# A change to a kernel

A Trainium2 kernel in Tile. Each change is traced through the code before it is run; then its result is given, and at the end why.

## The inputs

From the reference program:

~~~python
D_MODEL = 1024
BATCH = 1
SEQ = 512
DEPTH = 1
DEC_BATCH = 1
DEC_SEQ = 1024
PAST_LEN = 128
MLA_HEADS = 8
QK_NOPE = 128
QK_ROPE = 64
QK_HEAD = QK_NOPE + QK_ROPE
V_HEAD = 128
Q_LORA = 384
KV_LORA = 256
MLA_WIDTH = MLA_HEADS * V_HEAD
ROPE_THETA = 10000.0
Q_BLOCK = 128
SSM_EXPAND = 2
SSM_INNER = SSM_EXPAND * D_MODEL
SSM_HEADDIM = 64
SSM_HEADS = SSM_INNER // SSM_HEADDIM
SSM_GROUPS = 4
SSM_STATE = 128
SSM_CONV_DIM = SSM_INNER + 2 * SSM_GROUPS * SSM_STATE
CONV_WIDTH = 5
CHUNK = 128
EPS = 1e-6
IN_SIZES = (Q_LORA, KV_LORA, QK_ROPE, MLA_WIDTH,
            SSM_INNER, SSM_CONV_DIM, SSM_HEADS, SSM_HEADS,
            D_MODEL, D_MODEL)
N_IN = Q_LORA + KV_LORA + QK_ROPE + MLA_WIDTH + SSM_INNER + SSM_CONV_DIM + 2 * SSM_HEADS + 2 * D_MODEL
kernel_name = 'hybrid_mla_ssd_gated_encoder'
~~~

The reference program's inputs, by name, type and shape:

~~~text
x_prompt: float32 [1, 512, 1024]
x_sample: float32 [1, 1024, 1024]
c_prompt: float32 [1, 1024]
c_sample: float32 [1, 1024]
norm_g: float32 [1, 1024]
w_ada: float32 [1, 1024, 3072]
b_ada: float32 [1, 3072]
w_in: float32 [1, 1024, 8960]
q_a_norm: float32 [1, 384]
w_q_up: float32 [1, 384, 1536]
kv_a_norm: float32 [1, 256]
w_kv_up: float32 [1, 256, 2048]
q_norm: float32 [1, 192]
k_norm: float32 [1, 192]
w_proj_a: float32 [1, 1024, 1024]
conv_w: float32 [1, 5, 3072]
conv_b: float32 [1, 3072]
dt_bias_f: float32 [1, 32]
dt_bias_b: float32 [1, 32]
a_log_f: float32 [1, 32]
a_log_b: float32 [1, 32]
d_f: float32 [1, 32]
d_b: float32 [1, 32]
ssm_norm: float32 [1, 2048]
w_proj_b: float32 [1, 2048, 1024]
w_out: float32 [1, 1024, 1024]
~~~

## The kernel

This version passes the check below. Parts that the changes do not touch are left out, as marked.

~~~python
from itertools import chain
import numpy as np
import concourse.bass as bass
import concourse.tile as tile
from concourse import bacc as _bacc, mybir
from concourse.bass_utils import run_bass_kernel_spmd
F32 = mybir.dt.float32
F32R = mybir.dt.float32r
U8 = mybir.dt.uint8
AF = mybir.ActivationFunctionType
ALU = mybir.AluOpType
AX = mybir.AxisListType
PSUM = bass.MemoryType.PSUM
DRAM = bass.MemoryType.DRAM
P = 128
T = 1536
W = 512
NW = 3
DM = 1024
KD = 8
H = 8
NOPE = 128
ROPE = 64
QH = 192
G = 4
E = 8
HH = 2
PPB = 10
RP = 0
RM0, RM1 = 0.45, 0.45
LAG = 1
SBB = 2
GI = 2
STG = 3
KRB = 2
ASC = 0.85
PHB = 3
VLAG = 2
ABB = 4
HLEAD = 2
SLAG = 0
XPB = 1
T1B = 1
TMPB = 1
STB = 1
MODV = ["ABABABAB"] * 3
NV = (0, 1)
LXQ = "s"
ORDER = "a0 l0 n0 l1 m00 a1 n1 w l2 m01 m10 b00 b10 m11 n2 b01 b11 m20 m21 b02 b12"
POOLSUB = ()
HEAD = 0
PEND = 0
NSTEP = 1
NY = 1
cuts = (1, 7, 14, 21, 28)
EBB = 2
WV = "SAV"
SB0 = 1
XDP = (0, 0, 0, 0, 0)
COFF = 3
DOFF = 3
# ... lines 62 to 64 left out
KSB = 2
GTB = 1
NCH = 12
EPS = 1e-6
SEQS = ((0, 512), (512, 1024))
COLS = {}
_off = 0
for _n, _c in (("norm_g", 8), ("b_ada", 24), ("q_a", 3), ("kv_a", 2), ("conv_b", 24), ("conv_w", 120),
               ("ssm_norm", 16), ("d_f", 16), ("d_b", 16), ("qn", 1), ("kn", 1)):
    COLS[_n] = (_off, _c)
    _off += _c
NCOLS = _off
BLK_KRDT = 5
BLK_GATE = 6
BLK_Z = 14
BLK_XS = 30
BLK_B = 46
BLK_C = 50
BLK_GA = 54
BLK_GB = 62
NBLK = 70
def _body(nc, tc, A, O):
    V, S, GP, PE = nc.vector, nc.scalar, nc.gpsimd, nc.tensor
    pools = []
    def pool(name, bufs=1, space=None, side="left"):
        cm = tc.tile_pool(name=name, bufs=bufs, side=side) if space is None else tc.tile_pool(name=name, bufs=bufs, space=space)
        p = cm.__enter__()
        pools.append((name, cm))
        return p
    def close(*names):
        for name in names:
            i = max(i for i, (n, _) in enumerate(pools) if n == name)
            pools.pop(i)[1].__exit__(None, None, None)
    def r32(ap):
        return ap.bitcast(F32)
    def sub(out, a, b):
        V.tensor_tensor(out, a, b, op=ALU.subtract)
    def mm3(out, ah, al, bh, bl, first, last):
        PE.matmul(out, lhsT=ah, rhs=bh, start=first, stop=False)
        PE.matmul(out, lhsT=ah, rhs=bl, start=False, stop=False)
        PE.matmul(out, lhsT=al, rhs=bh, start=False, stop=last)
    def rstd(out, ss, n):
        S.activation(out, ss, AF.Ln, bias=epsc, scale=1.0 / n)
        S.activation(out, out, AF.Exp, scale=-0.5)
    const = pool("const")
    dram = pool("dram", space=DRAM)
    cols = const.tile([P, NCOLS], F32, name="cols")
    nc.sync.dma_start(out=cols, in_=A["cols"])
    rows = const.tile([P, 256], F32, name="rows")
    nc.sync.dma_start(out=rows, in_=A["rows"].partition_broadcast(P))
    cmat = const.tile([P, 5, P], F32, name="cmat")
    nc.sync.dma_start(out=cmat, in_=A["cmat"])
    maskb = const.tile([P, P], U8, name="maskb")
    ident, triF, triB, selL, selF = (cmat[:, i, :] for i in range(5))
    V.tensor_scalar(maskb, triF, -1.0, 1.0, op0=ALU.mult, op1=ALU.add)
    ones = const.tile([P, P], F32, name="ones")
    V.memset(ones, 1.0)
    epsc = const.tile([P, 1], F32, name="epsc")
    V.memset(epsc, EPS)
    half = const.tile([P, 8], F32, name="half")
    V.memset(half, -0.5)
    neg = const.tile([P, 8], F32, name="neg")
    V.memset(neg, -1.0)
    def col(name, i=0, n=1):
        o = COLS[name][0] + i
        return cols[:, o:o + n]
    cT = const.tile([P, KD, 2], F32, name="cT")
    nc.sync.dma_start(out=cT, in_=A["cT"])
    sc = const.tile([P, KD, 2], F32, name="sc")
    V.tensor_scalar(cT, cT, 0.5, None, op0=ALU.mult)
    S.activation(sc, cT, AF.Tanh)
    V.scalar_tensor_tensor(sc, sc, 1.0, cT, op0=ALU.add, op1=ALU.mult)
    cwh = const.tile([P, 144], F32, name="cwh")
    V.tensor_scalar(cwh, cols[:, COLS["conv_b"][0]:COLS["conv_b"][0] + 144], 0.5, None, op0=ALU.mult)
    dsum = const.tile([P, 16], F32, name="dsum")
    V.tensor_tensor(dsum, col("d_f", 0, 16), col("d_b", 0, 16), op=ALU.add)
    gqk = const.tile([P, 1], F32, name="gqk")
    V.tensor_tensor(gqk, col("qn"), col("kn"), op=ALU.mult)
    mod = const.tile([P, 2, KD, 2], F32, name="mod")
    gate = const.tile([P, KD, 2], F32, name="gate")
    qcT = [[dram.tile([P, W], F32, name=f"qcT{i}_{w}") for w in range(NW)] for i in range(5)]
    qnT = [[dram.tile([P, W], F32, name=f"qnT{i}_{w}") for w in range(NW)] for i in range(5)]
    krD = dram.tile([P, NCH, ROPE], F32, name="krD")
    sgA = [[dram.tile([P, W], F32, name=f"sgA{i}_{w}") for w in range(NW)] for i in range(8)]
    tga = [[dram.tile([P, W], F32, name=f"tga{i}_{w}") for w in range(NW)] for i in range(8)]
    tgb = [[dram.tile([P, W], F32, name=f"tgb{i}_{w}") for w in range(NW)] for i in range(8)]
    rsD = [[dram.tile([W], F32, name=f"rsD{i}_{w}") for w in range(NW)] for i in range(8)]
    aT = [[dram.tile([P, W], F32, name=f"aT{i}_{w}") for w in range(NW)] for i in range(8)]
    yT = [[dram.tile([P, W], F32, name=f"yT{i}_{w}") for w in range(NW)] for i in range(16)]
    arD = [dram.tile([64, P], F32, name=f"arD{c}") for c in range(NCH)]
    dtD = dram.tile([P, 4, 2, G, NCH * E], F32, name="dtD")
    xbD = [[dram.tile([P, W + P], F32, name=f"xbD{g}_{c}") for c in range(NCH)] for g in range(G)]
    sbD = [[dram.tile([P, W], F32, name=f"sbD{g}_{c}") for c in range(NCH)] for g in range(G)]
    scH = const.tile([P, KD, 2], F32R, name="scH")
    scL = const.tile([P, KD, 2], F32R, name="scL")
    V.tensor_copy(scH, sc)
    sub(scL, sc, r32(scH))
    hp = pool("hT")
    hH = [hp.tile([P, KD, W], F32R, name=f"hH{w}") for w in range(NW)]
    hL = [hp.tile([P, KD, W], F32R, name=f"hL{w}") for w in range(NW)]
    wp = pool("wp")
    mmp = pool("mmp", bufs=3, space=PSUM)
    smp = pool("smp", bufs=3, space=PSUM)
    pre0 = pool("pre")
    kd = pre0.tile([P, T], F32, name="kd", bufs=1)
    p0 = pool("p0")
    xts = []
    def load_x(w):
        xt = p0.tile([P, KD, W], F32, name="xt", bufs=3)
        for q in range(2):
            dict(s=nc.sync, a=nc.scalar, g=nc.gpsimd)[LXQ].dma_start(out=xt[:, 4 * q:4 * q + 4, :], in_=A["xT"][w, :, 4 * q:4 * q + 4, :])
        xts.append(xt)
    def norm_x(w):
        xt = xts[w]
        ss = p0.tile([P, W], F32, name="ss", bufs=2)
        eng = V if w in NV else GP
        for k in range(KD):
            if k == 0:
                S.activation(ss, xt[:, k, :], AF.Square)
            else:
                sq = p0.tile([P, W], F32, name="sq", bufs=3)
                S.activation(sq, xt[:, k, :], AF.Square)
                eng.tensor_tensor(ss, ss, sq, op=ALU.add)
        ps = smp.tile([P, W], F32, name="sm")
        PE.matmul(ps, lhsT=ones, rhs=ss, start=True, stop=True)
        rs = p0.tile([P, W], F32, name="rs", bufs=1)
        rstd(rs, ps, DM)
        V.tensor_tensor(xt, xt, rs.unsqueeze(1).broadcast_to([P, KD, W]), op=ALU.mult)
    def ada(hf):
        pss = [mmp.tile([2, W], F32, name="mm") for _ in range(2)]
        for k in range(KD):
            for j in range(2):
                o = (8 * j + 4 * hf) * P
                wa = p0.tile([P, W], F32, name="wa", bufs=8)
                nc.sync.dma_start(out=wa, in_=A["w_ada"][k, :, o:o + W])
                PE.matmul(pss[j], lhsT=sc[:, k, :], rhs=wa, start=k == 0, stop=k == KD - 1)
        pt = smp.tile([P, 2, 4, 2], F32, name="sm")
        for j in range(2):
            row = p0.tile([P, W], F32, name="row", bufs=1)
            S.copy(row[:2], pss[j])
            for m in range(4):
                PE.transpose(out=pt[:, j, m, :], in_=row[:2, m * P:(m + 1) * P], identity=ident[:2, :2])
        kk = slice(4 * hf, 4 * hf + 4)
        b4 = lambda name, i: col(name, i + 4 * hf, 4).unsqueeze(2).broadcast_to([P, 4, 2])
        V.tensor_tensor(mod[:, 1, kk], pt[:, 1], b4("b_ada", 8), op=ALU.add)
        V.scalar_tensor_tensor(mod[:, 1, kk], mod[:, 1, kk], 1.0, b4("norm_g", 0), op0=ALU.add, op1=ALU.mult)
        V.tensor_tensor(mod[:, 0, kk], pt[:, 0], b4("b_ada", 0), op=ALU.add)
    def modulate(w, hf):
        xt = xts[w]
        s = 0 if w == 0 else 1
        for k in range(4 * hf, 4 * hf + 4):
            if MODV[w][k] == "A":
                S.activation(xt[:, k, :], xt[:, k, :], AF.Identity, bias=mod[:, 0, k, s:s + 1], scale=mod[:, 1, k, s:s + 1])
                V.tensor_copy(hH[w][:, k, :], xt[:, k, :])
            else:
                V.tensor_scalar(xt[:, k, :], xt[:, k, :], mod[:, 1, k, s:s + 1], mod[:, 0, k, s:s + 1], op0=ALU.mult, op1=ALU.add)
                S.copy(hH[w][:, k, :], xt[:, k, :])
            (GP if (w, k) in POOLSUB else V).tensor_tensor(hL[w][:, k, :], xt[:, k, :], r32(hH[w][:, k, :]), op=ALU.subtract)
    def wsplit(src):
        ws = wp.tile([P, 4, P], F32, name="ws", bufs=2)
        nc.sync.dma_start(out=ws, in_=src)
        a = wp.tile([P, 4, P], F32R, name="wh", bufs=3)
        b = wp.tile([P, 4, P], F32R, name="wl", bufs=3)
        S.copy(a, ws)
        sub(b, ws, r32(a))
        return a, b
    wA = wB = None
    def ahead():
        nonlocal wA, wB
        wA = list(zip(*(wsplit(A["w_in"][BLK_KRDT, hf]) for hf in range(2))))
        wB = []
        for hf in range(2):
            ws = wp.tile([P, 4, P], F32, name="ws", bufs=2)
            nc.sync.dma_start(out=ws, in_=A["w_in"][0, hf])
            a, b = (p0.tile([P, W], F32, name="wa", bufs=8).bitcast(F32R).rearrange("p (k c) -> p k c", k=4) for _ in range(2))
            S.copy(a, ws)
            sub(b, ws, r32(a))
            wB.append((a, b))
        wB = list(zip(*wB))
    def begin(q, w):
        wh, wl = (wA, wB)[q]
        ps = mmp.tile([P, W], F32, name="mm")
        for k in range(KD):
            mm3(ps, wh[k // 4][:, k % 4, :], wl[k // 4][:, k % 4, :], hH[w][:, k, :], hL[w][:, k, :], k == 0, k == KD - 1)
        if q == 0:
            S.copy(kd[:, w * W:(w + 1) * W], ps)
        else:
            t = pre0.tile([P, W], F32, name="ft", bufs=2)
            S.copy(t, ps)
            nc.sync.dma_start(out=qcT[0][w], in_=t)
    for op in ORDER.split():
        dict(l=load_x, n=norm_x, a=ada, m=modulate, w=ahead, b=begin)[op[0]](*map(int, op[1:]))
    close("p0")
    yp = pool("yp", bufs=2, space=PSUM)
    p1 = pool("p1")
    pS = pool("pb", side="right")
    def wblock(blk):
        return zip(*(wsplit(A["w_in"][blk, hf]) for hf in range(2)))
    def gate_ada(q):
        ps = smp.tile([2, W], F32, name="sm")
        for k in range(KD):
            wa = p1.tile([P, W], F32, name="raw0", bufs=1)
            nc.sync.dma_start(out=wa, in_=A["w_ada"][k, :, 16 * P + q * W:16 * P + (q + 1) * W])
            hl = p1.tile([P, 2 * W], F32, name="raw1", bufs=1).bitcast(F32R)
            ah, al = hl[:, :W], hl[:, W:]
            S.copy(ah, wa)
            sub(al, wa, r32(ah))
            mm3(ps, scH[:, k, :], scL[:, k, :], ah, al, k == 0, k == KD - 1)
            yield
        row = tmp("ft")
        S.copy(row[:2], ps)
        pt = smp.tile([P, 4, 2], F32, name="sm")
        for m in range(4):
            PE.transpose(out=pt[:, m, :], in_=row[:2, m * P:(m + 1) * P], identity=ident[:2, :2])
        gt = gate[:, 4 * q:4 * q + 4, :]
        V.tensor_tensor(gt, pt, col("b_ada", 16 + 4 * q, 4).unsqueeze(2).broadcast_to([P, 4, 2]), op=ALU.add)
        V.tensor_scalar(gt, gt, 0.5, None, op0=ALU.mult)
    def inproj_steps(blk, evac):
        wh, wl = wblock(blk)
        for w in range(NW):
            ps = mmp.tile([P, W], F32, name="mm")
            for k in range(KD):
                mm3(ps, wh[k // 4][:, k % 4, :], wl[k // 4][:, k % 4, :], hH[w][:, k, :], hL[w][:, k, :], k == 0, k == KD - 1)
            evac(w, ps)
            yield
    def inproj(blk, evac):
        for _ in inproj_steps(blk, evac):
            pass
    def tmp(name="tmp"):
        return dict(tmp=pS, ft=pre0).get(name, p1).tile([P, W], F32, name=name, bufs=TMPB if name == "tmp" else 2)
    free = [kd]
    def chtile():
        return free.pop() if free else p1.tile([P, T], F32, name="ch", bufs=5)
    def rms_cols(tiles, gains, ss, n, w, dst):
        ws_ = slice(w * W, (w + 1) * W)
        ps = smp.tile([P, W], F32, name="sm")
        PE.matmul(ps, lhsT=ones, rhs=ss, start=True, stop=True)
        rs = tmp("zt")
        rstd(rs, ps, n)
        for t, g, d in zip(tiles, gains, dst):
            V.scalar_tensor_tensor(t[:, ws_], t[:, ws_], g, rs, op0=ALU.mult, op1=ALU.mult)
            nc.sync.dma_start(out=d[w], in_=t[:, ws_])
    def norm_qc():
        def squares(w, js):
            f = lambda: pS.tile([P, 2, HH, P], F32, name="ab", bufs=ABB).rearrange("p d h l -> p (d h l)")
            if len(js) == 2:
                ss, sq, ts = f(), f(), [f(), f()]
            else:
                ss = p1.tile([P, 2 * W], F32, name="raw1", bufs=1)
                ss, sq = ss[:, :W], ss[:, W:]
                ts = [tmp("ft"), tmp("ft"), p1.tile([P, W], F32, name="raw0", bufs=1)]
            for i, j in enumerate(js):
                nc.sync.dma_start(out=ts[i], in_=qcT[j][w])
                if i == 0:
                    S.activation(ss, ts[i], AF.Square)
                else:
                    S.activation(sq, ts[i], AF.Square)
                    V.tensor_tensor(ss, ss, sq, op=ALU.add)
            return ss, ts
        def scaled(w, js, ss, ts):
            ps = smp.tile([P, W], F32, name="sm")
            PE.matmul(ps, lhsT=ones, rhs=ss, start=True, stop=True)
            rstd(ss, ps, len(js) * P)
            for i, j in enumerate(js):
                V.scalar_tensor_tensor(ts[i], ts[i], col("kv_a" if len(js) == 2 else "q_a", i), ss, op0=ALU.mult, op1=ALU.mult)
                nc.sync.dma_start(out=qnT[j][w], in_=ts[i])
        last = None
        for item in [(w, js) for w in range(NW) for js in ((3, 4), (0, 1, 2))]:
            now = (*item, *squares(*item))
            yield
            if last:
                scaled(*last)
                yield
            last = now
        scaled(*last)
    def evsplit(hi, lo, src):
        S.copy(hi, src)
        sub(lo, src, r32(hi))
    def early():
        nonlocal p2c, qtab, krr, skr, wk0
        p2c = pool("p2c", side="right")
        qtab = p2c.tile([P, 8, 4, 32], F32, name="qtab")
        krr = p2c.tile([P, NCH, ROPE], F32, name="krr")
        skr = p2c.tile([P, NCH], F32, name="skr")
# ... lines 349 to 352 left out
        for tab, ro in ((ktab, 192), (qtab, 128)):
            for j, (tr, g0) in enumerate(((0, 0), (0, 32), (1, 32), (1, 0))):
                V.scalar_tensor_tensor(tab[:, :, j, :], rope[:, :, tr, :], -1.0 if j == 2 else 1.0,
                                       rows[:, ro + g0:ro + g0 + 32].unsqueeze(1).broadcast_to([P, 8, 32]), op0=ALU.mult, op1=ALU.mult)
        kr = cb[:, 0:768].rearrange("p (b r) -> p b r", b=NCH)
        nc.sync.dma_start(out=kr, in_=krD)
        krt = cb[:, 768:1536].rearrange("p (b r) -> p b r", b=NCH)
        kra = p1.tile([P, 2 * W], F32, name="raw1", bufs=1)[:, 0:768].rearrange("p (b r) -> p b r", b=NCH)
        S.activation(krt, kr, AF.Square)
        V.tensor_reduce(skr, krt, axis=AX.X, op=ALU.add)
        for (o, n) in SEQS:
            b0, nb = o // P, n // P
            bb = slice(b0, b0 + nb)
            V.tensor_tensor(kra[:, bb, :], kr[:, bb, :], ktab[:, :nb, 0:2, :].rearrange("p b t r -> p b (t r)"), op=ALU.mult)
            V.tensor_tensor(krt[:, bb, 0:32], kr[:, bb, 32:64], ktab[:, :nb, 2, :], op=ALU.mult)
            V.tensor_tensor(krt[:, bb, 32:64], kr[:, bb, 0:32], ktab[:, :nb, 3, :], op=ALU.mult)
        V.tensor_tensor(krr, kra, krt, op=ALU.add)
        load_qc(0, 0)
        wk0 = kv_weights(p2c, 0)
    QC = {}
    def loadsplit(pl, srcs, w):
        n = 6 if pl is p3 else 1
        hi = pl.tile([P, 4, W], F32R, name="hi", bufs=n)
        lo = pl.tile([P, 4, W], F32R, name="lo", bufs=n)
        for j in range(4):
            sg = pl.tile([P, W], F32, name="sg", bufs=4 if pl is p3 else 2)
            nc.sync.dma_start(out=sg, in_=srcs[j][w])
            evsplit(hi[:, j, :], lo[:, j, :], sg)
        return hi, lo
    def wq(src):
        ws = p3w.tile([P, 4, P], F32, name="ws", bufs=2)
        nc.sync.dma_start(out=ws, in_=src)
        a = p3w.tile([P, 4, P], F32R, name="wh", bufs=3)
        b = p3w.tile([P, 4, P], F32R, name="wl", bufs=3)
        evsplit(a, b, ws)
        return a, b
    def stage(src, n=W):
        sg = p2c.tile([P, W], F32, name="stg", bufs=STG)
        nc.sync.dma_start(out=sg[:, :n], in_=src)
        return sg[:, :n]
    def kv_weights(pl, hd):
        wkh = pl.tile([P, 2, 256], F32R, name="wkh", bufs=1 if pl is p2c else 2)
        wkl = pl.tile([P, 2, 256], F32R, name="wkl", bufs=1 if pl is p2c else 2)
        for k in range(2):
            evsplit(wkh[:, k, :], wkl[:, k, :], stage(A["w_kv"][hd, k], 256))
        return wkh, wkl
    def load_qc(si, w):
        o, n = SEQS[si]
        pq = p2c if (si, w) != (1, 0) else p2
        qh = pq.tile([P, 5, W], F32R, name="qh", bufs=1)
        ql = pq.tile([P, 5, W], F32R, name="ql", bufs=1)
        for j in (3, 4, 0, 1, 2):
            evsplit(qh[:, j, :], ql[:, j, :], stage(qnT[j][o // W + w]))
        QC[si, w] = (qh, ql)
    p2c = qtab = krr = skr = p2 = spp = wk0 = p3 = p3w = None
    NDT = 2 * G * NCH * E
    ND = G * NCH * E
# ... lines 410 to 417 left out
    for q in range(3):
        ps = smp.tile([P, 4, P], F32, name="sm")
        for i in range(4):
            c = q * 4 + i
            PE.transpose(out=ps[:, i, :], in_=kd[:, c * P:(c + 1) * P], identity=ident)
        S.copy(kr[:, q * 4:(q + 1) * 4, :], ps[:, :, 0:ROPE])
        for d in range(2):
            V.tensor_tensor(dtr[:, d, :, q * 4:(q + 1) * 4, :],
                            ps[:, :, 64 + 32 * d:96 + 32 * d].rearrange("p c (g e) -> p g c e", g=G),
                            rows[:, 32 * d:32 * d + 32].rearrange("p (g e) -> p g e", g=G).unsqueeze(2).broadcast_to([P, G, 4, E]),
                            op=ALU.add)
    nc.sync.dma_start(out=krD, in_=kr)
    x = fl(dtr)
    u = s0[:, NDT:]
    V.scalar_tensor_tensor(u, x, -1.0, x, op0=ALU.mult, op1=ALU.max)
    S.activation(u, u, AF.Exp, scale=-1.0)
    zz = s1[:, :NDT]
    V.tensor_scalar(zz, u, 2.0, None, op0=ALU.add)
    V.reciprocal(zz, zz)
    V.tensor_tensor(zz, zz, u, op=ALU.mult)
    z2 = u
    V.tensor_tensor(z2, zz, zz, op=ALU.mult)
# ... lines 440 to 443 left out
    V.scalar_tensor_tensor(pq, pq, 1.0, zz, op0=ALU.add, op1=ALU.mult)
    V.tensor_scalar(x, x, 0.0, None, op0=ALU.max)
    dt = fl(dta[0])
    V.scalar_tensor_tensor(dt, pq, 2.0, x, op0=ALU.mult, op1=ALU.add)
    ea = pS.tile([P, 2, P], F32, name="cu", bufs=2)[:, 0, 0:64]
# ... lines 449 to 455 left out
    for d, (tri, sel) in enumerate(((triF, selL), (triB, selF))):
        ps = smp.tile([P, ND], F32, name="sm")
        PE.matmul(ps, lhsT=tri, rhs=a[:, d].rearrange("p g c e -> p (g c e)"), start=True, stop=True)
        ac = dta[1][:, d].rearrange("p g c e -> p (g c e)")
        S.copy(ac, ps)
        pl = smp.tile([P, ND], F32, name="sm")
        PE.matmul(pl, lhsT=sel, rhs=ac, start=True, stop=True)
        dc = dta[2][:, d].rearrange("p g c e -> p (g c e)")
        V.tensor_tensor(dc, pl, ac, op=ALU.subtract)
        V.tensor_scalar(dc, dc, 0.0, None, op0=ALU.min)
# ... lines 466 to 474 left out
    for c in range(NCH):
        ps = smp.tile([64, P], F32, name="sm")
        PE.transpose(out=ps, in_=act[:, c, :], identity=ident)
        ar = pS.tile([P, 2, P], F32, name="cu", bufs=2)[0:64, 0]
# ... lines 479 to 482 left out
            def ev(w, ps):
                t = tmp("ft")
                S.copy(t, ps)
                nc.sync.dma_start(out=qcT[i][w], in_=t)
            return inproj_steps(i, ev)
        elif kind == "gate":
            def ev(w, ps):
                t = tmp("ft")
                S.activation(t, ps, AF.Tanh, scale=0.5)
                V.scalar_tensor_tensor(t, t, 1.0, ps, op0=ALU.add, op1=ALU.mult)
                nc.sync.dma_start(out=sgA[i][w], in_=t)
# ... lines 494 to 496 left out
            def ev(w, ps):
                t = tmp("ft")
                S.activation(t, ps, AF.Tanh, scale=0.5)
                nc.sync.dma_start(out=dst[i][w], in_=t)
            return inproj_steps((BLK_GA if kind == "ga" else BLK_GB) + i, ev)
    fillers = [("qc", i) for i in range(5)] + [(k, i) for k in ("gate", "ga", "gb") for i in range(8)]
    def conv_block(blk, out):
        tix = blk - BLK_XS
        raw1 = None
        def ev(w, ps):
            nonlocal raw1
            if w == 0:
                raw = p1.tile([P, W], F32, name="raw0", bufs=1)
                S.copy(raw, ps)
                conv(raw, 0, 512)
            else:
                if w == 1:
                    raw1 = p1.tile([P, 2 * W], F32, name="raw1", bufs=1)
                S.copy(raw1[:, (w - 1) * W:w * W], ps)
                if w == 2:
                    conv(raw1, 512, 1024)
        def conv(raw, o, n):
            acc = out[:, o:o + n]
            S.activation(acc, raw, AF.Identity, bias=cwh[:, tix:tix + 1], scale=cwh[:, 24 + 48 + tix:24 + 48 + tix + 1])
            for k in (1, 3, 0, 4):
                d = k - 2
                lo, hi = max(0, -d), min(n, n - d)
                V.scalar_tensor_tensor(acc[:, lo:hi], raw[:, lo + d:hi + d], cwh[:, 24 + 24 * k + tix:24 + 24 * k + tix + 1],
                                       acc[:, lo:hi], op0=ALU.mult, op1=ALU.add)
            S.activation(raw, acc, AF.Tanh)
            V.scalar_tensor_tensor(acc, raw, 1.0, acc, op0=ALU.add, op1=ALU.mult)
        inproj(blk, ev)
    pending = []
    for g in range(G):
# ... lines 531 to 541 left out
        dg = pS.tile([P, 4, 2, NCH, E], F32, name="dg", bufs=1)
        nc.sync.dma_start(out=dg.rearrange("p f d c e -> p f d (c e)"), in_=dtD[:, :, :, g, :])
        dt_, ac_, dd_, cd_ = (dg[:, i] for i in range(4))
        def tok(c, name, bufs):
            cs_ = slice(c * P, (c + 1) * P)
            px = smp.tile([P, W], F32, name="sm")
            for i in range(4):
                PE.transpose(out=px[:, i * P:(i + 1) * P], in_=xs[i][:, cs_], identity=ident)
            pb = smp.tile([P, P], F32, name="sm")
            PE.transpose(out=pb, in_=Bt[:, cs_], identity=ident)
            xb = pS.tile([P, W + P], F32, name=name, bufs=bufs)
            S.copy(xb[:, :W], px)
            S.copy(xb[:, W:], pb)
            return xb
        def weighted(px, d, c):
            xd = tmp()
            (GP if XDP[d] else V).tensor_tensor(xd.rearrange("p (e q) -> p e q", e=E), px.rearrange("p (e q) -> p e q", e=E),
                            dd_[:, d, c, :].unsqueeze(2).broadcast_to([P, E, 64]), op=ALU.mult)
            return xd
        def advance(st, ps, d, c, new):
            if st is None:
                S.copy(new, ps)
            else:
                (GP if XDP[2 + d] else V).tensor_tensor(new.rearrange("p (e q) -> p e q", e=E), st.rearrange("p (e q) -> p e q", e=E),
                                cd_[:, d, c, :].unsqueeze(2).broadcast_to([P, E, 64]), op=ALU.mult)
                V.tensor_tensor(new, new, ps, op=ALU.add)
            return new
        def prepass(o, n):
            c0, c1 = o // P, (o + n) // P
            st = None
            for c in range(c1 - 1, c0, -1):
                xb = tok(c, "xp", XPB)
                nc.sync.dma_start(out=xbD[g][c], in_=xb)
                xd = weighted(xb[:, :W], 1, c)
                ps = smp.tile([P, W], F32, name="sm")
                PE.matmul(ps, lhsT=xb[:, W:], rhs=xd, start=True, stop=True)
                st = advance(st, ps, 1, c, p1.tile([P, W], F32, name="raw0", bufs=1) if st is None else st)
                nc.sync.dma_start(out=sbD[g][c - 1], in_=st)
                yield
        def mainpass(o, n):
# ... lines 582 to 584 left out
            def head(c):
# ... lines 586 to 588 left out
                else:
                    xb = pS.tile([P, W + P], F32, name="xb", bufs=2)
# ... lines 591 to 593 left out
                if c < c1 - 1:
                    sb = pS.tile([P, W], F32, name="sb", bufs=SBB)
                    nc.sync.dma_start(out=sb, in_=sbD[g][c])
                pc = smp.tile([P, P], F32, name="sm")
                PE.matmul(pc, lhsT=Bt[:, cs_], rhs=Ct[:, cs_], start=True, stop=True)
                cu = pS.tile([P, 2, P], F32, name="cu", bufs=2)
# ... lines 600 to 602 left out
            def decays(c):
                eb = {}
                for d in [0] * (c > c0) + [1] * (c < c1 - 1):
                    eb[d] = pS.tile([P, 4, P], F32, name="eb", bufs=EBB)
                    r0 = 32 * d + 8 * g
                    for j in range(2):
                        nc.sync.dma_start(out=eb[d][j * 64:j * 64 + 64],
                                          in_=arD[c][r0:r0 + 8, :].rearrange("(i j) l -> j i l", j=2)[j].partition_broadcast(64))
                    S.activation(eb[d], eb[d], AF.Exp)
                stt[c]["eb"] = eb
            def carried(c):
                cs_ = slice(c * P, (c + 1) * P)
                eb = stt[c]["eb"]
                for d in sorted(eb):
                    st = stt[c]["sb" if d else "sf"]
                    ps = smp.tile([P, 4, P], F32, name="sm")
                    for i in range(4):
                        PE.matmul(ps[:, i, :], lhsT=st[:, i * P:(i + 1) * P], rhs=Ct[:, cs_], start=True, stop=True)
                    V.tensor_tensor(eb[d], eb[d], ps, op=ALU.mult)
                if len(eb) == 2:
                    (GP if XDP[4] else V).tensor_tensor(eb[1], eb[1], eb[0], op=ALU.add)
                stt[c]["off"] = eb[max(eb)]
            def state(c):
                stt[c]["sf"] = sf[0]
                if c < c1 - 1:
                    xd = weighted(stt[c]["xt"], 0, c)
                    ps = smp.tile([P, W], F32, name="sm")
                    PE.matmul(ps, lhsT=stt[c]["bt"], rhs=xd, start=True, stop=True)
                    sf[0] = advance(sf[0], ps, 0, c, pS.tile([P, W], F32, name="stf", bufs=2))
            def weights(c, u):
                cu = stt[c]["cu"]
                e0 = u * HH
                ab = pS.tile([P, 2, HH, P], F32, name="ab", bufs=ABB)
# ... lines 636 to 640 left out
                wt = pS.tile([P, HH, P], F32, name="wt", bufs=LAG + 2)
                t1 = pS.tile([P, HH, P], F32, name="t1", bufs=T1B)
# ... lines 643 to 656 left out
                        (GP if WV[2] == "P" else V).scalar_tensor_tensor(wt[:, e], cu[:, 0, :], dt_[:, 0, c, e0 + e:e0 + e + 1], t1[:, e], op0=ALU.mult, op1=ALU.add)
                else:
                    (GP if WV[2] == "P" else V).tensor_tensor(wt, wt, t1, op=ALU.add)
# ... lines 660 to 663 left out
            def products(c, u):
                e0 = u * HH
                wt = stt.pop((c, u))
                if u == 0:
                    stt[c]["py"] = yp.tile([P, 4, P], F32, name="py")
                py = stt[c]["py"]
                for e in range(e0, e0 + HH):
                    j = e % 2
                    PE.matmul(py[j * 64:j * 64 + 64, e // 2, :], lhsT=stt[c]["xt"][:, e * 64:e * 64 + 64], rhs=wt[:, e - e0, :], start=True, stop=True)
            def tail(c):
                cs_ = slice(c * P, (c + 1) * P)
                off = stt[c]["off"]
                V.tensor_tensor(off, off, stt[c]["py"], op=ALU.add)
                for i in range(4):
                    V.scalar_tensor_tensor(xs[i][:, cs_], xs[i][:, cs_], dsum[:, 4 * g + i:4 * g + i + 1], off[:, i, :],
                                           op0=ALU.mult, op1=ALU.add)
# ... lines 680 to 702 left out
        def filling():
            for i in range(cuts[g], cuts[g + 1]):
                yield from filler(*fillers[i])
        fill = filling()
        due = 0.0
        def feed(n):
            nonlocal due
            due += n
            while due >= 1:
                due -= 1
                next(fill, None)
        for _ in prepass(*SEQS[0]):
            feed(RP)
        pre = prepass(*SEQS[1])
        for i, _ in enumerate(mainpass(*SEQS[0])):
# ... lines 718 to 720 left out
        for _ in pre:
            pass
        for _ in mainpass(*SEQS[1]):
            feed(RM1)
        for _ in fill:
# ... lines 726 to 731 left out
        if g == G - 1:
            t = p1.tile([P, 2 * W], F32, name="raw1", bufs=1)
            ss = [t[:, :W], t[:, W:], p1.tile([P, W], F32, name="raw0", bufs=1)]
        else:
            ss = [pS.tile([P, 4, P], F32, name="eb", bufs=EBB).rearrange("p i l -> p (i l)") for _ in range(2)] + \
                 [pS.tile([P, W], F32, name="sb", bufs=SBB)]
        for i in range(4):
            def zev(w, ps, i=i, xs=xs, ss=ss):
                ws_ = slice(w * W, (w + 1) * W)
                t = tmp("zt")
                S.activation(t, ps, AF.Tanh, scale=0.5)
                V.scalar_tensor_tensor(t, t, 1.0, ps, op0=ALU.add, op1=ALU.mult)
                V.scalar_tensor_tensor(xs[i][:, ws_], t, 0.5, xs[i][:, ws_], op0=ALU.mult, op1=ALU.mult)
                q = tmp("zt") if i else ss[w]
                S.activation(q, xs[i][:, ws_], AF.Square)
                if i:
                    V.tensor_tensor(ss[w], ss[w], q, op=ALU.add)
            for _ in inproj_steps(BLK_Z + 4 * g + i, zev):
                next(beside, None)
        for _ in beside:
# ... lines 752 to 759 left out
        for _ in filler(*f):
# ... lines 761 to 766 left out
    def merge(*lists):
        out = []
        for r, l in enumerate(lists):
            scale, l = l if isinstance(l, tuple) else (1.0, l)
            out += [((i + 0.5) / len(l) * scale, r, i, f) for i, f in enumerate(l)]
        for _, _, _, f in sorted(out, key=lambda x: x[:3]):
            f()
    QR, KV, PT, GT = {}, {}, {}, {}
    def q_raw(si, pr, w):
        st = {}
        def start():
            if w == 0:
                wqh = p2.tile([P, 3, 384], F32R, name="wqh", bufs=1)
                wql = p2.tile([P, 3, 384], F32R, name="wql", bufs=1)
                for k in range(3):
                    evsplit(wqh[:, k, :], wql[:, k, :], stage(A["w_q"][pr, k], 384))
                QR[si, pr, "w"] = (wqh, wql)
            st["ssq"] = p2.tile([P, 4, 2], F32, name="ssq", bufs=2)
            st["qrw"] = p2.tile([P, 4, 2, P], F32, name="qrw", bufs=2)
            st["qrr"] = p2.tile([P, 4, 2, P], F32, name="qrr", bufs=2)
            st["qy"] = p2.tile([P, 4, 2, ROPE], F32, name="qy", bufs=1)
            st["qx"] = p2.tile([P, 4, 2, ROPE], F32, name="qx", bufs=1)
        def block(b):
# ... lines 790 to 792 left out
            ps = spp.tile([P, W], F32, name="sp")
# ... lines 794 to 796 left out
            sq = p2.tile([P, 2, QH], F32, name="sq", bufs=2)
# ... lines 798 to 806 left out
        def finish():
            rq = p2.tile([P, 4, 2], F32, name="rq", bufs=4)
            rqn = p2.tile([P, 4, 2], F32, name="rqn", bufs=4)
            V.tensor_scalar(st["ssq"], st["ssq"], QH * EPS, None, op0=ALU.add)
            GP.tensor_tensor(rq, st["ssq"], half[:, 0:8].rearrange("p (b h) -> p b h", h=2), op=ALU.pow)
            GP.tensor_tensor(rqn, rq, neg.rearrange("p (b h) -> p b h", h=2), op=ALU.mult)
            for d in range(2):
                GP.tensor_tensor(st["qrr"].rearrange("p b h d -> p (b h) d")[:, :, 64 * d:64 * d + 64],
                                 st["qy"].rearrange("p b h r -> p (b h) r"), st["qx"].rearrange("p b h r -> p (b h) r"), op=ALU.add)
            QR[si, pr, w] = (st["qrw"], st["qrr"], rq, rqn)
        return [start] + [lambda b=b: block(b) for b in range(4)] + [finish]
    def kv_prep(si, hd):
# ... lines 819 to 821 left out
        def weights():
            wk["w"] = wk0 if (si, hd) == (0, 0) else kv_weights(p2, hd)
        th.append(weights)
        for w in range(n // W):
            st = {}
            def half_window(w, b2, st):
                wkh, wkl = wk["w"]
                qh, ql = QC[si, w]
                if b2 == 0:
                    st["vh"] = p2.tile([P, 4, P], F32R, name="vh", bufs=4)
                    st["vl"] = p2.tile([P, 4, P], F32R, name="vl", bufs=4)
                    st["ssk"] = p2.tile([P, 4], F32, name="ssk", bufs=2)
                    st["krw"] = p2.tile([P, 4, P], F32, name="krw", bufs=KRB)
                ps = spp.tile([P, 2, 256], F32, name="sp")
# ... lines 836 to 841 left out
                sq = p2.tile([P, 2, QH], F32, name="sq", bufs=2)
# ... lines 843 to 846 left out
            def scale(w, st):
                rk = p2.tile([P, 4], F32, name="rk", bufs=2)
                bw = slice(o // P + w * 4, o // P + w * 4 + 4)
                V.tensor_tensor(st["ssk"], st["ssk"], skr[:, bw], op=ALU.add)
                V.tensor_scalar(st["ssk"], st["ssk"], 1.0 / QH, EPS, op0=ALU.mult, op1=ALU.add)
                GP.tensor_tensor(rk, st["ssk"], half[:, 0:4], op=ALU.pow)
                rkb = rk.unsqueeze(2).broadcast_to([P, 4, P])
                GP.tensor_tensor(st["krw"], st["krw"], rkb, op=ALU.mult)
                st["ks"] = p2.tile([P, 4, P], F32, name="ks", bufs=KSB)
                for d in range(2):
                    GP.tensor_tensor(st["ks"][:, :, 64 * d:64 * d + 64], krr[:, bw], rk.unsqueeze(2).broadcast_to([P, 4, ROPE]), op=ALU.mult)
            def turn_n(w, st):
                kh = p2.tile([P, W], F32R, name="kh", bufs=4)
                kl = p2.tile([P, W], F32R, name="kl", bufs=4)
                pn = spp.tile([P, W], F32, name="sp")
                for b in range(4):
                    PE.transpose(out=pn[:, b * P:(b + 1) * P], in_=st["krw"][:, b], identity=ident)
                evsplit(kh, kl, pn)
                st["k"] = (kh, kl)
            def turn_r(w, st):
                kx = p2.tile([P, W], F32R, name="kx", bufs=4)
                pk = spp.tile([P, W], F32, name="sp")
                for b in range(4):
                    PE.transpose(out=pk[:, b * P:(b + 1) * P], in_=st["ks"][:, b], identity=ident)
                S.copy(kx, pk)
                sub(kx[64:128], pk[64:128], r32(kx[64:128]))
                KV[si, hd, w] = (*st["k"], kx, st["vh"], st["vl"])
# ... lines 874 to 876 left out
    def scores(u):
# ... lines 878 to 882 left out
        def turn_n():
            qrw, qrr, rq, rqn = QR[si, hd // 2, w]
            nh = p2.tile([P, W], F32R, name="nh", bufs=2)
            nl = p2.tile([P, W], F32R, name="nl", bufs=2)
            pn = spp.tile([P, W], F32, name="sp")
            for b in range(4):
                PE.transpose(out=pn[:, b * P:(b + 1) * P], in_=qrw[:, b, h], identity=ident)
            S.activation(nh, pn, AF.Copy, scale=gqk)
            V.scalar_tensor_tensor(nl, pn, gqk, r32(nh), op0=ALU.mult, op1=ALU.subtract)
            st["n"] = (nh, nl)
        def turn_r():
            qrw, qrr, rq, rqn = QR[si, hd // 2, w]
            xh = p2.tile([P, W], F32R, name="xh", bufs=2)
            xl = p2.tile([64, W], F32R, name="xl", bufs=2)
            pk = spp.tile([P, W], F32, name="sp")
            for b in range(4):
                PE.transpose(out=pk[:, b * P:(b + 1) * P], in_=qrr[:, b, h], identity=ident)
            S.copy(xh, pk)
            sub(xl, pk[0:64], r32(xh[0:64]))
            st["x"] = (xh, xl)
            PT[u] = []
            st["su"] = p2.tile([P, nw, 4], F32, name="su", bufs=4)
        def block(b):
# ... lines 906 to 908 left out
            sm = p2.tile([P, 8], F32, name="smx", bufs=8)
            sps = []
            for k in range(nw):
                out = spp.tile([P, W], F32, name="sp")
# ... lines 913 to 924 left out
            pp = [p2.tile([P, W], F32, name="pp", bufs=PPB) for _ in range(nw)]
# ... lines 926 to 928 left out
        def gates():
# ... lines 930 to 933 left out
            pt = spp.tile([4, P], F32, name="sp")
            PE.transpose(out=pt, in_=su[:, 0], identity=ident)
            rt = p2.tile([4, P], F32, name="rt", bufs=2)
            S.copy(rt, pt)
            nc.sync.dma_start(out=rsD[hd][o // W + w].rearrange("(b q) -> b q", b=4), in_=rt)
            rb = p2.tile([P, W], F32, name="rb", bufs=1)
            nc.sync.dma_start(out=rb, in_=rsD[hd][o // W + w].partition_broadcast(P))
            gt = p2.tile([P, W], F32, name="gt", bufs=GTB)
# ... lines 942 to 946 left out
    def values(u):
# ... lines 948 to 951 left out
        def turn(sbk):
            tp = tpp.tile([P, W], F32, name="tp")
            for b in range(4):
                PE.transpose(out=tp[:, b * P:(b + 1) * P], in_=PT[u][b][sbk // 4][:, sbk % 4 * P:(sbk % 4 + 1) * P], identity=ident)
            ph = p2.tile([P, W], F32R, name="ph", bufs=PHB)
            pl = p2.tile([P, W], F32R, name="pl", bufs=PHB)
            evsplit(ph, pl, tp)
            st[sbk] = (ph, pl)
        def block(sbk):
            if sbk == 0:
                st["po"] = pop.tile([P, W], F32, name="po")
            vh, vl = KV[si, hd, sbk // 4][3:]
            mm3(st["po"], vh[:, sbk % 4, :], vl[:, sbk % 4, :], *st[sbk], sbk == 0, sbk == nb - 1)
            if sbk == nb - 1:
                gt = GT.pop(u)
                V.scalar_tensor_tensor(gt, st["po"], 0.5, gt, op0=ALU.mult, op1=ALU.mult)
                nc.sync.dma_start(out=aT[hd][o // W + w], in_=gt)
# ... lines 969 to 980 left out
    def prep(i, *fs):
        extra[max(i, first)][0] += fs
# ... lines 983 to 1031 left out
    mmp = pool("mm3", bufs=6, space=PSUM)
    p3 = pool("p3")
    acc = [p3.tile([P, KD, W], F32, name=f"acc{w}") for w in range(NW)]
    def product(ps, ws, ys, ks):
        for k in ks:
            (wh, wl), (yh, yl) = ws[k // 4], ys[k // 4]
            mm3(ps, wh[:, k % 4, :], wl[:, k % 4, :], yh[:, k % 4, :], yl[:, k % 4, :], k == ks[0], k == ks[-1])
    ys = [y0]
    for sweep in ((0,), (1, 2)):
        for m in range(8):
            ww = wq(A["w_pb"][0, m]) if sweep[0] or m else w0
            for w in sweep:
                ps = mmp.tile([P, W], F32, name="mm")
# ... lines 1045 to 1048 left out
    for kq in range(1, 4):
        ys = [loadsplit(p3, yT[4 * kq:4 * kq + 4], w) for w in range(NW)]
        for m in range(8):
            ww = wq(A["w_pb"][kq, m])
            for w in range(NW):
                ps = mmp.tile([P, W], F32, name="mm")
                product(ps, [ww], [ys[w]], range(4))
                V.tensor_tensor(acc[w][:, m, :], acc[w][:, m, :], ps, op=ALU.add)
                if kq == 3:
                    t = p3.tile([P, W], F32, name="tg", bufs=4)
                    nc.sync.dma_start(out=t, in_=tgb[m][w])
                    V.scalar_tensor_tensor(acc[w][:, m, :], t, 1.0, acc[w][:, m, :], op0=ALU.add, op1=ALU.mult)
    for kq in range(2):
        ys = [loadsplit(p3, aT[4 * kq:4 * kq + 4], w) for w in range(NW)]
        for m in range(8):
            ww = wq(A["w_pa"][kq, m])
            for w in range(NW):
                ps = mmp.tile([P, W], F32, name="mm")
                product(ps, [ww], [ys[w]], range(4))
                t = p3.tile([P, W], F32, name="tg", bufs=4)
# ... lines 1069 to 1072 left out
    for w in range(NW):
        for q in range(2):
            hi = p3.tile([P, 4, W], F32R, name="hi", bufs=6)
            lo = p3.tile([P, 4, W], F32R, name="lo", bufs=6)
# ... lines 1077 to 1079 left out
    for m in range(8):
        ww = [wq(A["w_out"][q, m]) for q in range(2)]
        for w in range(NW):
            s = 0 if w == 0 else 1
            ps = mmp.tile([P, W], F32, name="mm")
            product(ps, ww, mg[2 * w:2 * w + 2], range(8))
            t = p3.tile([P, W], F32, name="tg", bufs=4)
# ... lines 1087 to 1090 left out
def _rope_tables():
    half = ROPE // 2
    inv = np.exp(np.float32(-np.log(10000.0)) * np.arange(half, dtype=np.float32) / np.float32(half)).astype(np.float32)
    ang = np.arange(1024, dtype=np.float32)[:, None] * inv[None, :]
    t = np.stack([np.cos(ang), np.sin(ang)], 1).astype(np.float32)
    return np.ascontiguousarray(t.reshape(8, P, 2, half).transpose(1, 0, 2, 3))
def _constants():
    i = np.arange(P)
    ident = np.eye(P, dtype=np.float32)
    triF = (i[:, None] <= i[None, :]).astype(np.float32)
    triB = (i[:, None] >= i[None, :]).astype(np.float32)
    selL = np.zeros((P, P), np.float32)
    selL[P - 1] = 1.0
    selF = np.zeros((P, P), np.float32)
    selF[0] = 1.0
    cmat = np.ascontiguousarray(np.stack([ident, triF, triB, selL, selF], 1))
    return cmat, _rope_tables()
def _layout(d):
    d = {k: np.asarray(v) for k, v in d.items()}
    col = lambda v: v.reshape(-1, P).T
# ... lines 1111 to 1121 left out
    w_ada = d["w_ada"][0].reshape(KD, P, 3 * DM)
# ... lines 1123 to 1134 left out
def kernel(**inputs):
    arrays = _layout(inputs)
    nc = _bacc.Bacc("TRN2", target_bir_lowering=False, num_devices=1)
    A = {k: nc.dram_tensor(k, v.shape, mybir.dt.from_np(v.dtype), kind="ExternalInput").ap() for k, v in arrays.items()}
    O = {"oT": nc.dram_tensor("oT", (NW, 8, P, W), F32, kind="ExternalOutput").ap()}
    with tile.TileContext(nc) as tc:
        _body(nc, tc, A, O)
    if not nc.is_finalized():
        nc.finalize()
    r = run_bass_kernel_spmd(nc, [arrays], core_ids=[0])
    y = r.results[0]["oT"].transpose(0, 3, 1, 2).reshape(T, DM)
    return (np.ascontiguousarray(y[:512])[None], np.ascontiguousarray(y[512:])[None])
~~~

## The check

Each version is built for the chip and then run in the instruction-level simulator with its race detector on. The run must end, and the outputs must be finite and agree with the reference within bounds. A version can fail by a data race, a semaphore race, a deadlock, NaN or inf, wrong values, a read of memory that it has not written, or a refusal by the build. The simulator fills memory that was never written with NaN and refuses most reads of bytes that still belong to an earlier tile. Tile gives a tile its slot at its first write; tiles of one tag take their slots in the order in which the code first writes them, while other ready work may be reordered; a deadlock over slots is found when the kernel is built. The race detector takes semaphore waits and drains, with what follows from them, as order. Queue order serves between TensorE's matmuls and transposes, except in the row-tile case below; on another engine it does not order a compute instruction's write after an earlier compute instruction's read, whatever the distance. It also counts as data races, when nothing orders them, two engines on one PSUM bank and 32-partition quadrant, reads included; two matmuls from different row tiles of one tiling mode into one bank and quadrant; and two Pool instructions in which different Q7 cores both read or both write the same 16 partitions, the cores being counted from each operand's start partition. A wait on an engine's compute instruction covers its earlier compute instructions. Most reads of SBUF or PSUM bytes last written under another tensor's name are refused, padding included.

## Change 1, to the kernel above

~~~diff
--- before.py
+++ after.py
@@ -46,7 +46,7 @@
 MODV = ["ABABABAB"] * 3
 NV = (0, 1)
 LXQ = "s"
-ORDER = "a0 l0 n0 l1 m00 a1 n1 w l2 m01 m10 b00 b10 m11 n2 b01 b11 m20 m21 b02 b12"
+ORDER = "l0 a0 n0 l1 a1 m00 n1 w m01 l2 b00 b10 m10 m11 n2 b01 b11 m20 m21 b02 b12"
 POOLSUB = ()
 HEAD = 0
 PEND = 0
@@ -62,7 +62,7 @@
 TH0 = 4
 LT0 = 2
 AL0 = 1
-KSB = 2
+KSB = 1
 GTB = 1
 NCH = 12
 EPS = 1e-6
@@ -155,10 +155,6 @@
     dtD = dram.tile([P, 4, 2, G, NCH * E], F32, name="dtD")
     xbD = [[dram.tile([P, W + P], F32, name=f"xbD{g}_{c}") for c in range(NCH)] for g in range(G)]
     sbD = [[dram.tile([P, W], F32, name=f"sbD{g}_{c}") for c in range(NCH)] for g in range(G)]
-    scH = const.tile([P, KD, 2], F32R, name="scH")
-    scL = const.tile([P, KD, 2], F32R, name="scL")
-    V.tensor_copy(scH, sc)
-    sub(scL, sc, r32(scH))
     hp = pool("hT")
     hH = [hp.tile([P, KD, W], F32R, name=f"hH{w}") for w in range(NW)]
     hL = [hp.tile([P, KD, W], F32R, name=f"hL{w}") for w in range(NW)]
@@ -168,7 +164,7 @@
     pre0 = pool("pre")
     kd = pre0.tile([P, T], F32, name="kd", bufs=1)
     p0 = pool("p0")
-    xts = []
+    xts, rxs = [], []
     def load_x(w):
         xt = p0.tile([P, KD, W], F32, name="xt", bufs=3)
         for q in range(2):
@@ -176,7 +172,7 @@
         xts.append(xt)
     def norm_x(w):
         xt = xts[w]
-        ss = p0.tile([P, W], F32, name="ss", bufs=2)
+        ss = p0.tile([P, W], F32, name="ss", bufs=3)
         eng = V if w in NV else GP
         for k in range(KD):
             if k == 0:
@@ -187,23 +183,22 @@
                 eng.tensor_tensor(ss, ss, sq, op=ALU.add)
         ps = smp.tile([P, W], F32, name="sm")
         PE.matmul(ps, lhsT=ones, rhs=ss, start=True, stop=True)
-        rs = p0.tile([P, W], F32, name="rs", bufs=1)
-        rstd(rs, ps, DM)
-        V.tensor_tensor(xt, xt, rs.unsqueeze(1).broadcast_to([P, KD, W]), op=ALU.mult)
+        rstd(ss, ps, DM)
+        rxs.append(ss)
     def ada(hf):
-        pss = [mmp.tile([2, W], F32, name="mm") for _ in range(2)]
+        ps = mmp.tile([P, W], F32, name="mm")
         for k in range(KD):
+            wa = p0.tile([P, 2, W], F32, name="wa", bufs=4)
+            nc.sync.dma_start(out=wa, in_=A["w_ada"][k].rearrange("p (j c) -> p j c", j=3)[:, 0:2, hf * W:(hf + 1) * W])
             for j in range(2):
-                o = (8 * j + 4 * hf) * P
-                wa = p0.tile([P, W], F32, name="wa", bufs=8)
-                nc.sync.dma_start(out=wa, in_=A["w_ada"][k, :, o:o + W])
-                PE.matmul(pss[j], lhsT=sc[:, k, :], rhs=wa, start=k == 0, stop=k == KD - 1)
+                PE.matmul(ps[64 * j:64 * j + 2], lhsT=sc[:, k, :], rhs=wa[:, j, :], start=k == 0, stop=k == KD - 1)
         pt = smp.tile([P, 2, 4, 2], F32, name="sm")
+        row = p0.tile([P, W], F32, name="row", bufs=1)
         for j in range(2):
-            row = p0.tile([P, W], F32, name="row", bufs=1)
-            S.copy(row[:2], pss[j])
+            r = slice(64 * j, 64 * j + 2)
+            S.copy(row[r], ps[r])
             for m in range(4):
-                PE.transpose(out=pt[:, j, m, :], in_=row[:2, m * P:(m + 1) * P], identity=ident[:2, :2])
+                PE.transpose(out=pt[:, j, m, :], in_=row[r, m * P:(m + 1) * P], identity=ident[r, r])
         kk = slice(4 * hf, 4 * hf + 4)
         b4 = lambda name, i: col(name, i + 4 * hf, 4).unsqueeze(2).broadcast_to([P, 4, 2])
         V.tensor_tensor(mod[:, 1, kk], pt[:, 1], b4("b_ada", 8), op=ALU.add)
@@ -213,13 +208,10 @@
         xt = xts[w]
         s = 0 if w == 0 else 1
         for k in range(4 * hf, 4 * hf + 4):
-            if MODV[w][k] == "A":
-                S.activation(xt[:, k, :], xt[:, k, :], AF.Identity, bias=mod[:, 0, k, s:s + 1], scale=mod[:, 1, k, s:s + 1])
-                V.tensor_copy(hH[w][:, k, :], xt[:, k, :])
-            else:
-                V.tensor_scalar(xt[:, k, :], xt[:, k, :], mod[:, 1, k, s:s + 1], mod[:, 0, k, s:s + 1], op0=ALU.mult, op1=ALU.add)
-                S.copy(hH[w][:, k, :], xt[:, k, :])
-            (GP if (w, k) in POOLSUB else V).tensor_tensor(hL[w][:, k, :], xt[:, k, :], r32(hH[w][:, k, :]), op=ALU.subtract)
+            sh = mod[:, 0, k, s:s + 1]
+            V.scalar_tensor_tensor(xt[:, k, :], xt[:, k, :], mod[:, 1, k, s:s + 1], rxs[w], op0=ALU.mult, op1=ALU.mult)
+            S.activation(hH[w][:, k, :], xt[:, k, :], AF.Identity, bias=sh)
+            V.scalar_tensor_tensor(hL[w][:, k, :], xt[:, k, :], sh, r32(hH[w][:, k, :]), op0=ALU.add, op1=ALU.subtract)
     def wsplit(src):
         ws = wp.tile([P, 4, P], F32, name="ws", bufs=2)
         nc.sync.dma_start(out=ws, in_=src)
@@ -236,7 +228,8 @@
         for hf in range(2):
             ws = wp.tile([P, 4, P], F32, name="ws", bufs=2)
             nc.sync.dma_start(out=ws, in_=A["w_in"][0, hf])
-            a, b = (p0.tile([P, W], F32, name="wa", bufs=8).bitcast(F32R).rearrange("p (k c) -> p k c", k=4) for _ in range(2))
+            ab = p0.tile([P, 2, W], F32, name="wa", bufs=4).bitcast(F32R).rearrange("p j (k c) -> p j k c", k=4)
+            a, b = ab[:, 0], ab[:, 1]
             S.copy(a, ws)
             sub(b, ws, r32(a))
             wB.append((a, b))
@@ -261,23 +254,25 @@
     def wblock(blk):
         return zip(*(wsplit(A["w_in"][blk, hf]) for hf in range(2)))
     def gate_ada(q):
-        ps = smp.tile([2, W], F32, name="sm")
-        for k in range(KD):
-            wa = p1.tile([P, W], F32, name="raw0", bufs=1)
-            nc.sync.dma_start(out=wa, in_=A["w_ada"][k, :, 16 * P + q * W:16 * P + (q + 1) * W])
-            hl = p1.tile([P, 2 * W], F32, name="raw1", bufs=1).bitcast(F32R)
-            ah, al = hl[:, :W], hl[:, W:]
-            S.copy(ah, wa)
-            sub(al, wa, r32(ah))
-            mm3(ps, scH[:, k, :], scL[:, k, :], ah, al, k == 0, k == KD - 1)
+        ps = smp.tile([P, W], F32, name="sm")
+        for k in range(0, KD, 2):
+            wa = p1.tile([P, 2 * W], F32, name="raw1", bufs=1)
+            nc.sync.dma_start(out=wa.rearrange("p (k c) -> p k c", k=2),
+                              in_=A["w_ada"][k:k + 2, :, 16 * P + q * W:16 * P + (q + 1) * W].rearrange("k p c -> p k c"))
+            yield
+            for j in range(2):
+                PE.matmul(ps[64 * j:64 * j + 2], lhsT=sc[:, k + j, :], rhs=wa[:, j * W:(j + 1) * W], start=k == 0, stop=k == KD - 2)
             yield
         row = tmp("ft")
-        S.copy(row[:2], ps)
-        pt = smp.tile([P, 4, 2], F32, name="sm")
-        for m in range(4):
-            PE.transpose(out=pt[:, m, :], in_=row[:2, m * P:(m + 1) * P], identity=ident[:2, :2])
+        pt = smp.tile([P, 2, 4, 2], F32, name="sm")
+        for j in range(2):
+            r = slice(64 * j, 64 * j + 2)
+            S.copy(row[r], ps[r])
+            for m in range(4):
+                PE.transpose(out=pt[:, j, m, :], in_=row[r, m * P:(m + 1) * P], identity=ident[r, r])
         gt = gate[:, 4 * q:4 * q + 4, :]
-        V.tensor_tensor(gt, pt, col("b_ada", 16 + 4 * q, 4).unsqueeze(2).broadcast_to([P, 4, 2]), op=ALU.add)
+        V.tensor_tensor(gt, pt[:, 0], col("b_ada", 16 + 4 * q, 4).unsqueeze(2).broadcast_to([P, 4, 2]), op=ALU.add)
+        V.tensor_tensor(gt, gt, pt[:, 1], op=ALU.add)
         V.tensor_scalar(gt, gt, 0.5, None, op0=ALU.mult)
     def inproj_steps(blk, evac):
         wh, wl = wblock(blk)
~~~

### Trace

1. Hunks in order.
- `ORDER`: prologue steps reordered; touches tags `xt`, `wa`, `row`, `ss`, `mm`, `sm`.
- `KSB` 2 to 1: tag `ks` in `p2` gets one slot.
- `scH`, `scL` removed, with their two VectorE writes.
- `rxs` list added; `ss` bufs 2 to 3; `rs` removed, `rstd` now writes into `ss`; the in-place scaling of `xt` moves to `modulate`.
- `ada`: one `[P, W]` PSUM tile `ps` with groups at partitions 0-1 and 64-65; `wa` becomes `[P, 2, W]`, bufs 4; one `row`; transposes read `row[r]` with `ident[r, r]` into `pt`.
- `modulate`: three new instructions per k on `xt`, `hH`, `hL`, `rxs[w]`.
- `ahead`: `a`, `b` are halves of one `wa` tile.
- `gate_ada`: `raw1` holds two k at a time, plain fp32 matmuls into `ps[0:2]` and `ps[64:66]`, `pt` becomes `[P, 2, 4, 2]`, same transposes, one extra add.

2. Space in `p0`, per partition. `ss` grows by 2 KiB, `rs` frees 2 KiB, `wa` goes from 8 x 2 KiB to 4 x 4 KiB, 16 KiB both ways. `scH`/`scL` free a little. PSUM: `mmp` and `smp` keep 3 banks each; `pt` is 64 bytes, padded to one bank. No growth.

3. Does the new order read anything before it is written? `m00` needs `mod[:, :, 0:4]` (a0), `xts[0]` (l0), `rxs[0]` (n0): all earlier. `m01` needs a1, earlier. `b00`, `b10` need `hH[0]` k 0-7 (m00, m01) and `wA`, `wB` (w). `m10`, `m11` follow n1; `b01` follows both; `m20` follows l2 and n2. `rxs` is appended in the order 0, 1, 2, so `rxs[w]` matches.

4. Slots. `ss`: three tiles, three slots, each live through its `modulate`. `xt`: three in three. `wa`: a0 takes 8 tiles, a1 8, each released by its two matmuls; `ahead` then takes 2 of 4, held until `b12`, and no later `wa` tile exists in `p0`. `mm`: a0, a1, then six `begin` tiles, each released by its `S.copy`. `row`, bufs 1: a1's tile waits only for a0's transposes. No cycle forms here.

5. The `ada` load. `A["w_ada"][k]` is `[128, 3072]`; `j=3` gives c = 1024. For hf = 1 the columns are 512-1023 (j = 0) and 1536-2047 (j = 1). The old `o = (8*j + 4*hf)*P` gave 512 and 1536. They agree, and all of `wa` is written.

6. Do the two accumulation groups in `ps` clear each other's bits? At k = 0, j = 0 starts on partitions 0-1 (quadrant 0), j = 1 on partitions 64-65 (quadrant 2), same bank. The Trainium skill, "PSUM — Partial Sum Buffer", states that a first matmul clears the bank only on the quadrants it writes and that groups in different quadrants are independent. Trips k = 1 to 7 accumulate in each. Both matmuls read `sc` and `wa` from partition 0 with K = 128, so they differ in column tile only. The sums are right.

7. `S.copy(row[r], ps[r])`: input and output both start at 0, then both at 64. Only `row[0:2]` and `row[64:66]` are written, and only those are read. Both `ps` ranges were written by matmuls. `ident[64:66, 64:66]` is a 2 x 2 identity on partitions 64-65, the same start as `row[r]`.

8. Are the transposes into `pt` ordered? For j = 0 the operands `row[0:2, ...]` and `ident[0:2, 0:2]` start at partition 0; for j = 1 they start at partition 64. The Trainium skill, "TensorE: Matmul & The Clock Gate", states that the row position of a tile follows the start partition of the operands, and that a transpose is a matmul. So j = 0 runs in row tile 0 and j = 1 in row tile 64. Both have K = 2 and the same shapes, hence one tiling mode. Outputs are `pt[:, 0, m, :]`, bytes 0-31, and `pt[:, 1, m, :]`, bytes 32-63, of one tile: one bank, all four quadrants. The check counts two matmuls from different row tiles of one mode into one bank and quadrant as a race, and queue order does not serve across row tiles. The old code read `row[:2]` for both j, a single row tile.

9. Does a wait close it indirectly? The j = 1 transposes wait for `S.copy(row[64:66], ps[64:66])`. That copy waits for the last matmul into `ps`, which precedes every transpose. In the old code `row` was a fresh tile per j with bufs 1, so the second copy waited for the first four transposes to release the slot. That wait is gone with the move of `row = p0.tile(...)` out of the loop: the second copy writes partitions 64-65, which the j = 0 transposes never read. Tile gives two TensorE instructions on one bank queue order alone. Even a coarser dependency on `row` would have to be assumed, and no printed line supplies it. Transpose (j = 0, m = 3) and transpose (j = 1, m = 0) therefore stand with no semaphore between them, in `ada(0)`, the second step of `ORDER`.

10. `modulate`. Old result: x·rs·scale + shift. New: (xt·scale)·rxs, then `hH` = that + shift rounded to float32r, and `hL` = (xt + shift) − `hH`. Same value. All operands start at partition 0; `bias=sh` is a `[P, 1]` SBUF pointer. `rstd(ss, ps, DM)` overwrites `ss` after the matmul that reads it, since it consumes that matmul's output.

11. `ahead`: `ab[:, 0]`, `ab[:, 1]` are each `[P, 4, 128]`, written by `S.copy` and `sub` before `begin` reads them.

12. `gate_ada`. k = 0, 2, 4, 6; start at 0, stop at `KD - 2` = 6. j = 0 sums even k, j = 1 odd k, and the extra add joins them, each VectorE instruction with one PSUM input. Its transposes repeat the fault of steps 8 and 9, later in the run. The new `yield` holds `raw1` between load and use; the caller that interleaves it is left out.

13. `KSB = 1`: `scale` of one window must wait for `turn_r` of the previous one. The lines of `kv_prep` that order these are left out, so no deadlock can be shown from the printed code.

14. Weighing. Values, space and slots close on the printed lines. The row-tile conflict on `pt` in `ada(0)` is structural, the same on every schedule, and met at the start. A slot deadlock from `KSB` or `raw1` would surface at build, earlier, but is only possible. The forecast is a data race on the PSUM bank of `pt`.

Verdict before the run: it fails with a data race (chance of passing: 14 in 100).

### Result

The version failed with a data race.

~~~text
PsumBankConflict: PSUM bank conflict (core 0): PE WRITE(sm_459) and the earlier PE WRITE(sm_459) both use PSUM bank 3, partitions 0-31, and nothing orders them: the earlier instruction is PE instruction #20 and engine PE is only synchronized with PE instructions through #16. PSUM collision: two Tensor Engine matmuls from different row tiles (stationary operands at SBUF partitions 0 and 64, tiling mode 32x128) write the same PSUM bank quadrant (partitions 0-127 and 0-127) without ordering. The PE array runs different row tiles of one tiling mode concurrently; on trn2 this is NRT error 1004 (PSUM_COLLISION) at 4 or more fp32 columns per matmul and silently wrong sums at 1-2 columns.
Prior Instruction I-465 :  PE Matmult out=[dt.float32@sm_459_set+6:[[16, 128], [1, 2]]] in=[dt.float32@cmat_64_set:[[640, 2], [1, 2]], dt.float32@row_460_set+384:[[512, 2], [1, 128]]] start_tensor_calc=True stop_tensor_calc=True is_transpose=True tile_size=(32, 128) tile_position=(0, 0)  update:S[PE_49]+=4
Current Instruction I-467 :  PE Matmult wait:S[Activation_49]>=11 out=[dt.float32@sm_459_set+8:[[16, 128], [1, 2]]] in=[dt.float32@cmat_64_set+41024:[[640, 2], [1, 2]], dt.float32@row_460_set+32768:[[512, 2], [1, 128]]] start_tensor_calc=True stop_tensor_calc=True is_transpose=True tile_size=(32, 128) tile_position=(64, 0) 
~~~

## Trying a fix

Steps 8 and 9 found it: `sm_459` is `pt` in `ada(0)`, I-465 (PE #20) is j = 0, m = 3, and I-467 is j = 1, m = 0, with order only through #16, the last matmul into `ps`. Each row tile needs its own bank, in `gate_ada` too.

~~~diff
--- before.py
+++ after.py
@@ -193,5 +193,5 @@
             for j in range(2):
                 PE.matmul(ps[64 * j:64 * j + 2], lhsT=sc[:, k, :], rhs=wa[:, j, :], start=k == 0, stop=k == KD - 1)
-        pt = smp.tile([P, 2, 4, 2], F32, name="sm")
+        pt = [smp.tile([P, 4, 2], F32, name="sm") for _ in range(2)]
         row = p0.tile([P, W], F32, name="row", bufs=1)
         for j in range(2):
@@ -199,10 +199,10 @@
             S.copy(row[r], ps[r])
             for m in range(4):
-                PE.transpose(out=pt[:, j, m, :], in_=row[r, m * P:(m + 1) * P], identity=ident[r, r])
+                PE.transpose(out=pt[j][:, m, :], in_=row[r, m * P:(m + 1) * P], identity=ident[r, r])
         kk = slice(4 * hf, 4 * hf + 4)
         b4 = lambda name, i: col(name, i + 4 * hf, 4).unsqueeze(2).broadcast_to([P, 4, 2])
-        V.tensor_tensor(mod[:, 1, kk], pt[:, 1], b4("b_ada", 8), op=ALU.add)
+        V.tensor_tensor(mod[:, 1, kk], pt[1], b4("b_ada", 8), op=ALU.add)
         V.scalar_tensor_tensor(mod[:, 1, kk], mod[:, 1, kk], 1.0, b4("norm_g", 0), op0=ALU.add, op1=ALU.mult)
-        V.tensor_tensor(mod[:, 0, kk], pt[:, 0], b4("b_ada", 0), op=ALU.add)
+        V.tensor_tensor(mod[:, 0, kk], pt[0], b4("b_ada", 0), op=ALU.add)
     def modulate(w, hf):
         xt = xts[w]
@@ -265,13 +265,13 @@
             yield
         row = tmp("ft")
-        pt = smp.tile([P, 2, 4, 2], F32, name="sm")
+        pt = [smp.tile([P, 4, 2], F32, name="sm") for _ in range(2)]
         for j in range(2):
             r = slice(64 * j, 64 * j + 2)
             S.copy(row[r], ps[r])
             for m in range(4):
-                PE.transpose(out=pt[:, j, m, :], in_=row[r, m * P:(m + 1) * P], identity=ident[r, r])
+                PE.transpose(out=pt[j][:, m, :], in_=row[r, m * P:(m + 1) * P], identity=ident[r, r])
         gt = gate[:, 4 * q:4 * q + 4, :]
-        V.tensor_tensor(gt, pt[:, 0], col("b_ada", 16 + 4 * q, 4).unsqueeze(2).broadcast_to([P, 4, 2]), op=ALU.add)
-        V.tensor_tensor(gt, gt, pt[:, 1], op=ALU.add)
+        V.tensor_tensor(gt, pt[0], col("b_ada", 16 + 4 * q, 4).unsqueeze(2).broadcast_to([P, 4, 2]), op=ALU.add)
+        V.tensor_tensor(gt, gt, pt[1], op=ALU.add)
         V.tensor_scalar(gt, gt, 0.5, None, op0=ALU.mult)
     def inproj_steps(blk, evac):
~~~

Two live `sm` tiles lie in different banks, so the two row tiles no longer meet, and a slot's next user waits for the VectorE reads. PSUM space is unchanged. `gate_ada` now wants up to three `sm` slots of three, but `ps` is released by its second copy, which needs no further slot. The remaining risk is what the race may have hidden. Passing is likely. Chance of passing: 80 in 100.

The patched version passed the check.

The run confirms that separate `pt` tiles clear the reported race in `ada`, that no race is reported in `gate_ada`, and that the version builds and agrees with the reference; it was not run on a chip. The patch cures the fault and keeps the change, at the price of a second `sm` slot during the transposes. "Each row tile needs its own bank" is too strong: one shared row tile, or a wait between the two groups, would also serve. The `gate_ada` hunks were not tested alone.

## Why change 1 failed

The rule that decides the case comes from the message and from the Trainium skill, "PSUM — Partial Sum Buffer": different row tiles of one tiling mode may not write one bank quadrant unordered. In the original kernel both j of `ada` read `row[:2]`, a single row tile, so queue order sufficed. On a chip (not run), the skill page gives silently wrong sums at 1-2 fp32 columns, and these outputs have 2.

The trace in hindsight. Steps 8 and 9 decided it and named the exact pair, (j = 0, m = 3) against (j = 1, m = 0). The message confirms step 9's claim that the copy's wait stops at the last matmul into `ps`. The transposes that step 12 flagged in `gate_ada` are mended in the patched version as well, though no run reported them. Steps 12 and 13 stopped at left-out lines: the caller of `gate_ada`, and parts of `kv_prep`. The patched version built and passed, so neither `KSB = 1` nor the `yield` holding `raw1` deadlocks over slots there; the patch touches neither.

To carry over. When a change moves the operands of a matmul or transpose to another start partition, check whether two row tiles of one tiling mode now write one PSUM bank and quadrant, and trace which TensorE instruction the later one's wait really covers.
